# A change to a kernel

A Trainium2 kernel in raw Bass. Each change is traced through the code before it is run; then its result is given, and at the end why.

## The inputs

From the reference program:

~~~python
D_MODEL = 1024
BATCH = 1
SEQ = 512
DEPTH = 1
GRID_W = 64
CTX_LEN = 256
NORM_EPS = 1e-6
N_MOD = 6
NA_HEADS = 16
NA_HEAD_DIM = 64
NA_WIDTH = NA_HEADS * NA_HEAD_DIM
NA_KH = 8
NA_KW = 16
ROPE_BASE = 10000.0
SSD_WIDTH = 2 * D_MODEL
SSD_HEAD_DIM = 64
SSD_HEADS = SSD_WIDTH // SSD_HEAD_DIM
SSD_GROUPS = 4
SSD_STATE = 128
SSD_CONV = 5
SSD_CHUNK = 128
SSD_XBC = SSD_WIDTH + 2 * SSD_GROUPS * SSD_STATE
N_EXPERTS = 16
EXPERT_FF = 2048
EC_CAPACITY_FACTOR = 2
IN_COLS = 3 * NA_WIDTH + SSD_WIDTH + SSD_XBC + 2 * SSD_HEADS + 2 * D_MODEL
DEPTH_2 = 2
HEAD_DIM = 64
N_HEADS = D_MODEL // HEAD_DIM
N_HEADS_A = N_HEADS // 4
N_HEADS_B = N_HEADS // 4
N_HEADS_C = N_HEADS - N_HEADS_A - N_HEADS_B
WIDTH_A = N_HEADS_A * HEAD_DIM
WIDTH_B = N_HEADS_B * HEAD_DIM
WIDTH_C = N_HEADS_C * HEAD_DIM
DIFF_DIM = HEAD_DIM // 2
ROPE_THETA = 500000.0
ROPE_FRACTION = 4
Q_BLOCK = 128
MOBA_BLOCK = 256
MOBA_TOPK = 3
MOBA_Q_CHUNK = 32
SW_BLOCK = 128
CONV_WIDTH = 3
EPS = 1e-6
def setup_inputs(seed=0):
    out = dict(first_inputs(seed))
    for name, value in second_inputs(seed + 1).items():
        if name != "x":
            out[name + "_2"] = value
    return out
def setup_inputs(seed=0):
    import zlib
    import numpy as np
    out = dict(_drawn_inputs(seed))
    spreads = {}
    factors = {'norm_post_ffn': 7.358,
     'na_rpb': 8.0,
     'ssd_d_skip': 3.347,
     'g_mix_2': 3.477,
     'lambda_k1_2': 4.677,
     'lambda_q2_2': 3.232,
     'lambda_k2_2': 3.15,
     'g_diff_2': 5.768,
     'g_ffn_2': 3.087,
     'conv_b_2': 5.911,
     'g_final_2': 2.839}
    for name, (base, spread) in spreads.items():
        noise = np.random.default_rng([zlib.crc32(name.encode()), seed]).standard_normal(out[name].shape)
        drawn = base * np.exp(spread * noise) if base else spread * noise
        out[name] = jnp.asarray(drawn.astype(out[name].dtype))
    for name, factor in factors.items():
        out[name] = (out[name] * factor).astype(out[name].dtype)
    return out
~~~

## The kernel

This version passes the check below. Parts that the changes do not touch are left out, as marked.

~~~python
import itertools
import math
import numpy as np
import concourse.bass as bass
from concourse import mybir
from contextlib import ExitStack
F32 = mybir.dt.float32
I32 = mybir.dt.int32
ALU = mybir.AluOpType
ACT = mybir.ActivationFunctionType
AX = mybir.AxisListType
EPS = 1e-6
# ... lines 13 to 18 left out
    parts, at, n = [], {}, 0
# ... lines 20 to 22 left out
        at[name] = (n, n + a.shape[1])
# ... lines 24 to 26 left out
        at[group] = (sum(b - a for g, (a, b) in at.items() if len(g) == 1), n)
# ... lines 28 to 64 left out
        self.at, self.count, self.final = {}, {}, False
    def restart(self):
        self.count, self.final = {}, True
    def up(self, sem, *keys, by=1):
        v = self.count.get(id(sem), 0) + by
        self.count[id(sem)] = v
        for k in keys:
            assert self.at.setdefault(k, (sem, v)) == (sem, v), k
        return sem, by
    def now(self, sem, back=0):
        return sem, max(self.count.get(id(sem), 1) - back, 1)
# ... lines 76 to 92 left out
        self.n, self.taken, self.user, self.held = 0, {}, {}, set()
    def take(self, key, among=None):
        free = [k for k in among or range(len(self.bufs)) if k not in self.held]
        k = min(free, key=lambda k: self.taken.get(k, k - 100))
        self.n += 1
        before, self.taken[k], self.user[k], self.place[key] = self.user.get(k), self.n, key, k
        return self.bufs[k], before
    def hold(self, *keys):
        self.held.update(self.place[key] for key in keys)
    def let(self, *keys):
        for key in keys:
# ... lines 104 to 106 left out
    def of(self, key):
        return self.bufs[self.place.get(key, 0)]
# ... lines 109 to 139 left out
def build(nc, A, out):
    ctx = ExitStack()
    with ctx:
        arena = ctx.enter_context(nc.sbuf_tensor("arena", [128, 53200], F32))
        psum = ctx.enter_context(nc.psum_tensor("psum", [128, 4096], F32))
        sems = {}
        def S(name):
            if name not in sems:
                sems[name] = ctx.enter_context(nc.semaphore(name))
            return sems[name]
        M = Marks()
        up, at, now, mark = M.up, M.get, M.now, M.mark
# ... lines 152 to 157 left out
        def rep(ap, n):
            return ap.unsqueeze(1).to_broadcast([ap.shape[0], n, ap.shape[1]])
# ... lines 160 to 174 left out
        def con(name):
            return cplace[name]
        consts = place(at_["a"][1])
        csrc = con_load("a", consts)
        ident, ones, sel = con("ident"), con("ones"), con("sel")
        NW = 5
# ... lines 181 to 187 left out
        BASE = top[0]
# ... lines 189 to 193 left out
        PS = Pool([psum[:, 512 * i:512 * i + 512] for i in range(8)])
        PALL, PA, PG = list(range(8)), [3, 4, 5, 6, 7], [0, 1, 2]
# ... lines 196 to 201 left out
        slots = list(range(NW))
        def sp_block(sp, key, nk, n, src):
            buf, before = W.take(key, slots)
            if before:
                sp.wait_ge(*at("wfree", before))
            sp.dma_start(r3(buf[:, 0:nk * n], n), src).then_inc(*up(S(f"w_in{W.place[key]}"), ("wfull", key), by=16))
        def sp_cols(sp, nm, src, rows, c0, n, r0=0):
# ... lines 209 to 216 left out
        def open_bank(pe, key, pool):
            bank, before = PS.take(key, pool)
            if before:
                pe.wait_ge(*at("free", before))
            return bank
        def shaped(bank, l, r):
            return bank[0:math.prod(l.shape[1:]), 0:math.prod(r.shape[1:])]
        def pe_gemm(pe, nm, nkt, n, outs, stat, mov, pool, done):
            step = WSLOT // n
            for idx, i in enumerate(outs):
                b = open_bank(pe, (nm, i), pool)
                for kt in range(nkt):
                    if idx == 0 and kt % step == 0:
                        pe.wait_ge(*at("wfull", (nm, kt // step)))
                    w = wt(nm, kt, n)
                    l, r = stat(i, kt, w), mov(i, kt, w)
                    mm = pe.matmul(shaped(b, l, r), l, r, start=kt == 0, stop=kt == nkt - 1)
# ... lines 234 to 236 left out
                    if keys:
                        mm.then_inc(*up(S(done), *keys))
                yield
        def pe_turn(pe, key, pool, tiles, done):
            b = open_bank(pe, key, pool)
            for c, x in enumerate(tiles):
                k, m = x.shape[0], x.shape[1]
                t = pe.transpose(b[0:m, c * k:(c + 1) * k], x, ident[0:k, 0:k])
            t.then_inc(*up(S(done), ("full", key)))
# ... lines 246 to 287 left out
        rm, rx = small[:, 224:228], small[:, 228:232]
        ym, yx = small[:, 232:236], small[:, 236:240]
# ... lines 290 to 297 left out
        def dve_branch_root(dve, nm, i):
            dve_root(dve, ("ms", nm, 1, i), col(msum[0], i), col(msum[1], i), col(ym, i), ("ym", nm, i), col(rm, i), ("rm", nm, i))
        HALF = [slice(0, 512), slice(512, 1024)]
# ... lines 301 to 306 left out
        def act_tile_sums(act, nm, X, i, junk, halves=(0, 1)):
            for h in halves:
                act.wait_ge(*at("X", nm, i, h))
# ... lines 310 to 316 left out
        def dve_tile_rows(dve, nm, X, i, xn):
            dve_tile_root(dve, nm, i)
            dve.tensor_scalar(xn[:, i, 0:512], X[:, i, 0:512], rx[:, i:i + 1], None, ALU.mult).then_inc(*up(S("dve_xn"), ("xn", nm, i, 0)))
        def act_tile_rows(act, nm, X, i, xn):
            act.wait_ge(*at("rx", nm, i))
            act.activation(xn[:, i, 512:1024], X[:, i, 512:1024], ACT.Copy, bias=0.0, scale=rx[:, i:i + 1]).then_inc(*up(S("act_xn"), ("xn", nm, i, 1)))
        def pe_tile_turn(pe, nm, i, xn, pools):
            for h in range(2):
# ... lines 325 to 329 left out
                t.then_inc(*up(S("pe_turn"), ("full", key)))
# ... lines 331 to 353 left out
        HT = r3(sb(BASE, 6144), 768)
# ... lines 355 to 380 left out
        def pe_ada_product(pe, chunk, half):
            a = ("ada", chunk, half)
            b = open_bank(pe, a, PALL)
            for kt in range(8):
                if kt % 4 == 0:
                    pe.wait_ge(*at("wfull", (a, kt // 4)))
                g = kt % 3
                mm = pe.matmul(b[32 * g:32 * g + 32, :], cv3[:, kt, :], wt(a, kt, 512), start=kt < 3, stop=kt > 4)
                if kt % 4 == 3:
                    mm.then_inc(*up(S("pe_ada"), ("wfree", (a, kt // 4)), ("full", a) if kt == 7 else ("half", a)))
# ... lines 391 to 394 left out
        def pe_ada_cols(pe, chunk, half, r):
            b = open_bank(pe, ("cols", chunk, half), PALL)
            pe.wait_ge(*at("ada_r", ("ada", chunk, half)))
            for i in range(4):
                mm = pe.matmul(b[:, 2 * i:2 * i + 2], r[0:96, i * 128:(i + 1) * 128], sel[0:96, :], start=True, stop=True)
            mm.then_inc(*up(S("pe_ada"), ("full", ("cols", chunk, half))))
# ... lines 401 to 650 left out
        def pe_conv(pe, nm, i, pool):
            for part, a, z in ((1, 0, 512), (2, 512, 768)):
                b = open_bank(pe, (nm, i, part), pool)
                for kt in range(8):
                    if i == 0 and part == 1 and kt % 4 == 0:
                        pe.wait_ge(*at("wfull", (nm, kt // 4)))
                    if nm == "BF" and i == 0:
                        pe.wait_ge(*at("HT", *(("x", kt) if part == 1 else ("c", kt // 2))))
                    mm = pe.matmul(b[:, 0:z - a], wt(nm, kt, 512)[:, i * 128:(i + 1) * 128], HT[:, kt, a:z], start=kt == 0, stop=kt == 7)
# ... lines 660 to 662 left out
                mm.then_inc(*up(S("pe_conv"), *keys))
# ... lines 664 to 739 left out
        def pe_dt(pe):
            b = open_bank(pe, "dt", PALL)
            pe.wait_ge(*at("wfull", ("dt", 0)))
            w = r3(W.of(("dt", 0))[:, 0:512], 64)
            for i in range(6):
                for kt in range(8):
                    mm = pe.matmul(b[:, i * 64:(i + 1) * 64], HT[:, kt, i * 128:(i + 1) * 128], w[:, kt, :], start=kt == 0, stop=kt == 7)
            mm.then_inc(*up(S("pe_dt"), ("full", "dt"), ("wfree", ("dt", 0))))
# ... lines 748 to 753 left out
            pe.matmul(b[:, 192:384], con("uge"), a3[:, :, 32:64], start=True, stop=True).then_inc(*up(S("pe_dt"), ("full", "ac")))
            b = open_bank(pe, "atot", PALL)
            pe.matmul(b[:, 0:384], ones, d1, start=True, stop=True).then_inc(*up(S("pe_dt"), ("full", "atot")))
# ... lines 757 to 779 left out
        def dve_dt(dve):
# ... lines 781 to 784 left out
            dve.tensor_tensor(r3(dt, 64), r3(PS.of("dt")[:, 0:384], 64), rep(dtb, 6), ALU.add).then_inc(*up(v, ("free", "dt")))
# ... lines 786 to 803 left out
            dve.tensor_tensor(r3(d1, 64), r3(dt, 64), rep(nA, 6), ALU.mult).then_inc(*up(v, ("a",)))
# ... lines 805 to 808 left out
            dve.tensor_copy(ac3[:, :, 32:64], r3(b[:, 192:384], 32)).then_inc(*up(v, ("free", "ac"), ("ac",)))
# ... lines 810 to 814 left out
            dve.tensor_tensor(early, con("uge"), ident, ALU.subtract).then_inc(*up(v))
# ... lines 816 to 966 left out
        def pe_second(pe, g, n, pool):
# ... lines 968 to 975 left out
            for h in range(4):
                hh = 4 * hq + h
                mm = pe.matmul(y[:, hh * 64:hh * 64 + 64], r3(rows_of(n_of(g, n), 0), 128)[:, h, :], xs2[g % 2][:, c, hh * 64:hh * 64 + 64], start=True, stop=True)
            mm.then_inc(*up(S("pe_y"), ("yd", g, c, hq)))
# ... lines 980 to 1122 left out
        def dve_first(dve, g, n):
# ... lines 1124 to 1140 left out
            dve.copy_predicated(r3(rows_of(k, 0), 128), rep(early.bitcast(I32), 4), r3(rows_of(k, 1), 128)).then_inc(*up(S("dve_sel"), ("sel", g, n)))
# ... lines 1142 to 1180 left out
        def pool_first(pool, g, n):
# ... lines 1182 to 1184 left out
            pool.tensor_tensor(e, e, rep(CBB[c % 2], 4), ALU.mult).then_inc(*up(S("pool_M"), ("M", g, n)))
# ... lines 1186 to 1228 left out
        def pe_att_2(pe, J, pool):
            def scores(i, u):
                for c, (a, z) in enumerate(u.rows):
                    b = open_bank(pe, ("s2", J.id, i, c), pool)
# ... lines 1233 to 1237 left out
            def turn(i, u):
                for c, h in u.turns:
                    key = ("t2", J.id, i, c)
                    b = open_bank(pe, key, pool)
# ... lines 1242 to 1245 left out
            def values(i, u):
# ... lines 1247 to 1249 left out
                b = open_bank(pe, ("o2", J.id, p), pool)
# ... lines 1251 to 1259 left out
                for n, (dst, lhs, rhs) in enumerate(steps):
                    for h in range(2):
                        mm = pe.matmul(dst(b[64 * h:64 * h + 64, :]), lhs(h), rhs(h), start=n == 0, stop=n == len(steps) - 1)
                mm.then_inc(*up(S("pe_value"), ("full", ("o2", J.id, p))))
            def means(i, u):
                if u.last and u.two:
                    b = open_bank(pe, ("hm", J.id, u.pair), PG)
# ... lines 1267 to 1273 left out
        def act_att_2(act, J):
# ... lines 1275 to 1288 left out
            def outs(i, u):
# ... lines 1290 to 1295 left out
                elif u.last and p % 2:
# ... lines 1297 to 1383 left out
        def pe_rope_proj(pe, nm, i, src, key, pool):
            b = open_bank(pe, (key, "raw"), pool)
            if i == 0:
                pe.wait_ge(*at("wfull", (nm, 0)))
            for kt in range(8):
                mm = pe.matmul(b, wt(nm, kt, 256)[:, i * 128:(i + 1) * 128], src[:, kt, 0:512], start=kt == 0, stop=kt == 7)
            return mm
# ... lines 1391 to 1398 left out
        def dve_rope(dve, key, tmp, sin, half, dests, before=()):
# ... lines 1400 to 1437 left out
        mix = r3(sb(o + 4096, 2048), 1024)
# ... lines 1439 to 1444 left out
        nacos, nasin, near, edge = con("nacos"), con("nasin"), con("near"), con("edge")
# ... lines 1446 to 1452 left out
        class Near:
# ... lines 1454 to 1476 left out
            def values(self, u):
                V = nv2[u.n // 2]
                left = lambda j: lambda h: V[:, j, 64 * (4 * (u.n % 2) + 2 * u.r + h):64 * (4 * (u.n % 2) + 2 * u.r + h) + 64]
                pt = lambda a, n: lambda h: sb(PT1[h] + a, n)
                steps = [(lambda b: b, left(4 + e), pt(1024 + 512 * e, 512)) for e in range(2)]
                for g in (3, 2, 1):
                    q0 = 3 - g
                    steps.append((lambda b, q0=q0: b[:, 128 * q0:128 * q0 + 256], left(g),
                                  lambda h, q0=q0: r3(sb(PT1[h] + 128 * q0, 1280), 640)[:, :, 0:128]))
                steps.append((lambda b: b[:, 384:512], left(0), pt(384, 128)))
                steps.append((lambda b: b[:, 0:128], left(0), pt(512, 128)))
# ... lines 1488 to 1495 left out
            def pool_tables(self, pool, i):
                if i % 4 == 3 and i < 31:
                    pool_near_edge(pool, i // 4 + 1)
                elif i % 4 == 0 and i:
# ... lines 1500 to 1523 left out
        def pool_near_mid(pool, p):
            for c in range(2):
                if p:
                    pool.wait_ge(*at("max2", "na", 4 * p - 1, c))
                for e in range(2):
                    keys = [("near_tab", p, c, 1)] if e else []
                    pool.tensor_tensor(r3(ntab[c][1][:, 128 * e:128 * e + 128], 16), r3(braw[c], 32)[:, :, 16 * e:16 * e + 16],
                                       rep(near[:, 16 * e:16 * e + 16], 8), ALU.add).then_inc(*up(S("pool_near"), *keys))
# ... lines 1532 to 1538 left out
        def pe_na_qk(pe, n, pool):
            for r in range(4):
                nm, i = ("qk"[r // 2], n), r % 2
                mm = pe_rope_proj(pe, nm, i, HT, ("na", n, r), pool)
                mm.then_inc(*up(S("pe_qk"), ("full", (("na", n, r), "raw")), *([("wfree", (nm, 0))] if r == 1 else [])))
                if r > 1:
                    b = open_bank(pe, ("kc", n, i), pool)
                    for kt in range(8):
                        mm = pe.matmul(b[:, 0:256], wt(nm, kt, 256)[:, i * 128:(i + 1) * 128], HT[:, kt, 512:768], start=kt == 0, stop=kt == 7)
                    mm.then_inc(*up(S("pe_qk"), ("full", ("kc", n, i)), *([("wfree", (nm, 0))] if r == 3 else [])))
# ... lines 1549 to 1572 left out
        def wait_all(e, keys):
            for k in keys:
                e.wait_ge(*at(*k))
# ... lines 1576 to 1605 left out
        def dve_na_qk(dve, n, after=None):
# ... lines 1607 to 1609 left out
            for r in range(4):
                if r:
                    dve_na_rope(dve, n, r - 1)
                elif after is not None:
# ... lines 1614 to 1694 left out
        def pe_branch_na(pe):
            for half in range(2):
                if half:
                    run(pe_gates(pe, "n", 1, PALL))
# ... lines 1699 to 1701 left out
                run(pe_gemm(pe, ("bn", half), 8, 512, range(4), lambda i, kt, w: w[:, i * 128:(i + 1) * 128],
                            lambda i, kt, w: oT1[:, kt, :], PALL, "pe_branch"))
# ... lines 1704 to 1719 left out
        X = r3(sb(BASE, 4096), 1024)
        HTm = r3(sb(SB + 11264, 4096), 512)
        HT2 = r3(sb(PB, 4096), 512)
        def sp_out1(sp):
            for half in range(2):
                sp_cols(sp, ("wo1", half), A["w_out"], 1024, 512 * half, 512)
# ... lines 1726 to 1729 left out
        gam1 = sb(BASE + 4096, 1024)
        def pe_out1(pe):
            for j in range(8):
                pe.wait_ge(*at("uT", j))
            def banks_of(i):
                return [[PS.place[(("wo1", h), i)]] for h in range(2)]
            halves = [pe_gemm(pe, ("wo1", h), 8, 512, range(4), lambda i, kt, w: uT[:, kt, i * 128:(i + 1) * 128], lambda i, kt, w: w, PALL, "pe_out1")
                      for h in range(2)]
            for i in range(4):
# ... lines 1739 to 1742 left out
                if i:
                    pe_tile_turn(pe, "r1", i - 1, h2, banks_of(i - 1))
# ... lines 1745 to 1747 left out
            pe_tile_turn(pe, "r1", 3, h2, banks_of(3))
            pe_logits(pe, 3, banks_of(3))
        def act_out1(act):
            act.wait_ge(*at("branch_end"))
            act.dma_start(X, xT).then_inc(*up(S("X_io"), ("X_in",), by=16))
            for k in range(4):
                act.wait_ge(*at("gam", 2 if k < 2 else 5, k % 2))
            act.dma_start(gam1, gamD[0:1, :].rearrange("a n -> (a n)").partition_broadcast(128)).then_inc(*up(S("gain_in"), ("gam1",), by=16))
# ... lines 1756 to 1761 left out
            for i in range(4):
                for h in range(2):
                    act.wait_ge(*at("full", (("wo1", h), i)))
                    act_branch_half(act, "r1", h, i, PS.of((("wo1", h), i)), junk2)
                if i:
                    act_tile_cols(act, "r1", i - 1, 1, HTm, SC2, SH2)
                act_tile_sums(act, "r1", X, i, junk2)
                act_tile_rows(act, "r1", X, i, h2)
                act.dma_start(xD[:, i, :], X[:, i, :]).then_inc(*up(S("X_io"), *([("X_out",)] if i == 3 else []), by=16))
            act_tile_cols(act, "r1", 3, 1, HTm, SC2, SH2)
        def dve_out1(dve):
# ... lines 1773 to 1785 stand in the diff
                    dve_logits(dve, i - 2)
                dve_tile_rows(dve, "r1", X, i, h2)
            dve_logits(dve, 2)
            dve_tile_cols(dve, "r1", 3, 0, HTm, SC2, SH2)
            dve_logits(dve, 3)
        def pool_out1(pool):
            pool.memset(wr_, 0.0).then_inc(*up(S("pool_wr"), ("wr_0",)))
            pool.memset(small[:, 252:253], 0.0).then_inc(*up(S("pool_wr"), ("wr0",)))
# ... lines 1794 to 1798 left out
        MS = PB + 4 * WSLOT
        TS = DSLOT + 4 * WSLOT
        posf, kk_ = sb(MS, 512), sb(MS + 512, 512)
        posi = posf.bitcast(I32)
        aff = sb(MS + 1152, 64)
        slot, iota, m8, inv2 = sb(TS, 64), sb(TS + 64, 64), sb(TS + 128, 8), sb(TS + 136, 4)
# ... lines 1805 to 1809 left out
        def act_tables(act):
            act.wait_ge(*at("slot"))
            act.wait_ge(*at("xs", "r1", 3, 1))
# ... lines 1813 to 1828 left out
        def dve_angles(dve, n):
# ... lines 1830 to 1841 left out
            dve.tensor_scalar(kk_, ang, 1.0 / (2 * math.pi), 0.25 if turn else 0.0, ALU.mult, ALU.add).then_inc(*up(v))
            for step in (ALU.add, ALU.subtract):
                dve.wait_ge(*now(v))
                dve.tensor_scalar(kk_, kk_, MAGIC, None, step).then_inc(*up(v))
            for C in (C1, C2, C3):
                dve.wait_ge(*now(v))
                dve.scalar_tensor_tensor(out=ang, in0=kk_, scalar=-C, in1=ang, op0=ALU.mult, op1=ALU.add).then_inc(*up(v))
# ... lines 1849 to 1853 left out
        def dve_lambdas(dve):
# ... lines 1855 to 1860 left out
            dve.tensor_reduce(lamv[:, 0:4], r3(lam4[:, 0:128], 32), AX.X, ALU.add).then_inc(*up(v, ("lamsum",)))
# ... lines 1862 to 1865 left out
            for l in range(2):
                dve.tensor_scalar(lamv[:, 8 + l:9 + l], lamv[:, 8 + l:9 + l], -inits[l], None, ALU.add).then_inc(*up(v))
                dve.tensor_scalar(gd[:, l:l + 1], gd[:, l:l + 1], 1.0 - inits[l], None, ALU.mult).then_inc(*up(v))
            mark(("tables",), v)
        Pb, Pg = r3(sb(SB + 4096, 512), 128), r3(sb(SB + 4608, 512), 128)
        xgb, yob = r3(sb(SB, 1024), 128), sb(SB + 2048, 1024)
        PTm = [sb(SB + 1024 + 512 * i, 512) for i in range(2)]
        hidT = r3(sb(SB + 9216, 2048), 128)
# ... lines 1874 to 1880 stand in the diff
        def pe_logits(pe, i, pools):
            b = open_bank(pe, ("lgr", i), pools[0])
            if i == 0:
                pe.wait_ge(*at("wr"))
                pe.wait_ge(*at("sel16", 96))
            for h in range(2):
                pe.wait_ge(*at("HT", "r1", i, h))
            for kt in range(8):
                g = kt % 4
                mm = pe.matmul(b[32 * g:32 * g + 32, 0:128], r3(wr_, 32)[:, kt, :], HTm[:, kt, i * 128:(i + 1) * 128], start=kt < 4, stop=kt > 3)
            mm.then_inc(*up(S("pe_router"), ("full", ("lgr", i))))
            if i == 0:
                open_bank(pe, "logits", pools[1])
# ... lines 1894 to 1897 left out
        def pe_logit_rows(pe, i):
            pe.wait_ge(*at("logR", i))
            pe.matmul(PS.of("logits")[:, i * 16:(i + 1) * 16], logR[:, i * 128:(i + 1) * 128], sel16, start=True, stop=True).then_inc(
                *up(S("pe_router"), ("full", "logits") if i == 3 else ("logit", i)))
        def dve_logits(dve, i):
            key = ("lgr", i)
            dve.wait_ge(*at("full", key))
            dve.tensor_copy(logR[:, i * 128:(i + 1) * 128], PS.of(key)[:, 0:128]).then_inc(*up(S("dve_router"), ("free", key), ("logR", i)))
        def pe_router(pe):
            for i in range(4):
                if i == 0:
                    pe.wait_ge(*at("aff"))
# ... lines 1910 to 1917 stand in the diff
            for i in range(4):
                for hf_ in range(2):
                    act.wait_ge(*at("full", ("h2", i, hf_)))
                    act.activation(h2[:, i, hf_ * 512:hf_ * 512 + 512], PS.of(("h2", i, hf_)), ACT.Copy, bias=0.0, scale=1.0).then_inc(
                        *up(S("act_h2"), ("free", ("h2", i, hf_)), ("h2", i, hf_)))
        def dve_router(dve):
            v = S("dve_router")
            b = r3(PS.of("logits")[:, 0:64], 16)
            dve.wait_ge(*at("full", "logits"))
            dve.tensor_reduce(sv16[:, 0:4], b, AX.X, ALU.max).then_inc(*up(v))
            dve.wait_ge(*now(v))
            dve.tensor_tensor(r3(aff, 16), b, bc(sv16[:, 0:4], 16), ALU.subtract).then_inc(*up(v, ("free", "logits"), ("logmax",)))
            dve.wait_ge(*at("affe"))
            dve.tensor_reduce(sv16[:, 4:8], r3(aff, 16), AX.X, ALU.add).then_inc(*up(v))
            dve.wait_ge(*now(v))
            dve.reciprocal(sv16[:, 4:8], sv16[:, 4:8]).then_inc(*up(v))
# ... lines 1934 to 1955 stand in the diff
                dve.wait_ge(*at("full", ("xg", m - 1, 1)))
                dve.wait_ge(*at("Pg", m - 1, 3))
            for i in range(4):
                dve.tensor_tensor(r3(Pb[:, i, :], 64), bc(slot[:, i * 16 + 2 * m:i * 16 + 2 * m + 2], 64), rep(iota, 2),
                                  ALU.is_equal).then_inc(*up(S("dve_P"), ("Pm", m, i)))
        def pool_places(pool, m):
            if m:
                pool.wait_ge(*at("full", ("PT", m - 1)))
# ... lines 1964 to 1968 left out
        def pe_gather(pe, m, parts=(0, 1)):
            for q_ in parts:
                b = open_bank(pe, ("xg", m, q_), PALL)
                a, z = GATHER[q_]
                for kt in range(a, z):
                    for i in range(4):
# ... lines 1975 to 1978 left out
                        mm = pe.matmul(b[:, (kt - a) * 128:(kt - a + 1) * 128], h2[:, i, kt * 128:(kt + 1) * 128], Pb[:, i, :], start=i == 0, stop=i == 3)
                mm.then_inc(*up(S("pe_xg"), ("full", ("xg", m, q_))))
# ... lines 1981 to 1984 left out
            pe_turn(pe, ("PT", m), PALL, [Pg[:, i, :] for i in range(4)], "pe_turn")
# ... lines 1986 to 1999 left out
        def pe_scatter(pe, m):
# ... lines 2001 to 2003 left out
            for i in range(4):
                for n in range(2):
                    b = open_bank(pe, ("sc", m, i, n), PALL)
                    pe.matmul(b, PTm[m % 2][:, i * 128:(i + 1) * 128], yob[:, n * 512:n * 512 + 512], start=True, stop=True).then_inc(
                        *up(S("pe_sc"), ("full", ("sc", m, i, n))))
        def pe_last_sums(pe, tiles, pool):
            for i in tiles:
                for n in range(2):
                    b = open_bank(pe, ("sc", 7, i, n), pool)
# ... lines 2013 to 2027 left out
                        t = dve.tensor_copy(d, PS.of(key))
                    t.then_inc(*up(S("dve_sc"), ("free", key), ("moe", m, i, n)))
        def sp_once(sp, n):
            if n == 0:
                slots[:] = range(NW, NW + 8)
            elif n == 8:
                slots[:] = range(NW)
            elif n == 13:
                for h in range(2):
# ... lines 2037 to 2059 stand in the diff
            blocks = itertools.count()
            def block(key, src, r0, c0):
                if m == 0:
                    sp_once(sp, next(blocks))
                sp_block(sp, key, 2, 1024, src[r0:r0 + 256, c0:c0 + 1024].rearrange("(k p) n -> p k n", p=128))
            for s in range(2):
                for wn, w in (("g", A["w_exp_gate"]), ("u", A["w_exp_up"])):
                    for kb in range(4):
                        for j in range(2):
# ... lines 2069 to 2072 left out
        def pe_pair(pe, names, nkb, lhs, key):
            banks = [open_bank(pe, (key, n), PALL) for n in range(2)]
            for kb in range(nkb):
                for j in range(2):
                    pe.wait_ge(*at("wfull", (names[j], kb)))
                for k in range(2):
                    kt = 2 * kb + k
                    for n in range(2):
                        for j in range(2):
                            w = W.of((names[j], kb))[:, k * 1024 + n * 512:k * 1024 + n * 512 + 512]
                            mm = pe.matmul(banks[n][64 * j:64 * j + 64, :], lhs[:, kt, 64 * j:64 * j + 64], w, start=kt == 0, stop=kt == 2 * nkb - 1)
                            keys = [("wfree", (names[j], kb))] if k and n else []
                            if kt == 2 * nkb - 1 and j:
                                keys.append(("full", (key, n)))
                            if keys:
                                mm.then_inc(*up(S("pe_pair"), *keys))
                yield kb
        def pe_hidden_turn(pe, m, s):
            for n in range(2):
                pe.wait_ge(*at("hid", m, s, n))
                pe_turn(pe, ("hidT", m, s, n), PALL, [hidb[s][:, n * 512 + j * 128:n * 512 + (j + 1) * 128] for j in range(4)], "pe_turn")
        def pe_experts(pe, m):
            pe.wait_ge(*at("xgs", m, 0 if m else "a"))
            for s in range(2):
                for wn in ("g", "u"):
                    for kb in pe_pair(pe, [("e", m, s, wn, j) for j in range(2)], 4, xgb, ("hid", m, s, wn)):
# ... lines 2099 to 2101 left out
                        elif s == 0 and wn == "g" and kb == 1:
# ... lines 2103 to 2109 left out
            for kb in pe_pair(pe, [("d", m, j) for j in range(2)], 8, hidT, ("yo", m)):
# ... lines 2111 to 2117 left out
                elif kb == 5:
                    pe_last_sums(pe, range(3), [k for k in PALL if k not in [PS.place[(("yo", 7), n)] for n in range(2)]])
# ... lines 2120 to 2171 left out
        junkm = [hidb[0][:, HALF[h]] for h in range(2)]
        def pe_moe_end(pe):
# ... lines 2174 to 2177 left out
            pe_last_sums(pe, (3,), PALL)
            pe_last_scatter(pe, (3,))
        def act_moe_end(act):
            act.dma_start(gcon, gsrc).then_inc(*up(S("con_in"), ("gcon",), by=16))
            act.preload_act_table_set(LNEXP)
            for i in range(6):
# ... lines 2184 to 2187 left out
                if 0 < i < 5:
                    act_tile_sums(act, "r2", X, i - 1, junkm)
                    act_tile_rows(act, "r2", X, i - 1, h2)
                if i > 1:
                    act_tile_cols(act, "r2", i - 2, 1, HT2, attn_scale(0), None)
        def dve_moe_end(dve):
            dve.wait_ge(*at("gam2"))
            for i in range(6):
                if i < 4:
                    dve_branch_root(dve, "r2", i)
                    for h in range(2):
                        key = ("sc", 7, i, h)
                        dve.scalar_tensor_tensor(out=moe[:, i, HALF[h]], in0=PS.of(key), scalar=rm[:, i:i + 1], in1=gam2[:, HALF[h]], op0=ALU.mult,
                                                 op1=ALU.mult).then_inc(*up(S("dve_res"), ("free", key), ("mg", "r2", i, h)))
                        if i == 3:
                            if h == 0:
                                dve.wait_ge(*at("X_back", i))
                            dve.wait_ge(*now(S("dve_res")))
                            dve.tensor_tensor(X[:, i, HALF[h]], X[:, i, HALF[h]], moe[:, i, HALF[h]], ALU.add).then_inc(*up(S("dve_res"), ("X", "r2", i, h)))
                if 0 < i < 5:
                    dve_tile_rows(dve, "r2", X, i - 1, h2)
                if i > 1:
                    dve_tile_cols(dve, "r2", i - 2, 0, HT2, attn_scale(0), None)
        def pool_moe_end(pool):
            for i in range(3):
                pool.wait_ge(*at("X_back", i))
                for h in range(2):
                    pool.wait_ge(*at("mg", "r2", i, h))
                    pool.tensor_tensor(X[:, i, HALF[h]], X[:, i, HALF[h]], moe[:, i, HALF[h]], ALU.add).then_inc(*up(S("pool_res"), ("X", "r2", i, h)))
# ... lines 2217 to 2261 left out
        def pe_qk_2(pe, L, n, pool):
            for r in range(4):
                nm, i = (("q2", "k2")[r // 2], L, n), r % 2
                mm = pe_rope_proj(pe, nm, i, HT2, rope2(L, n, r), pool)
                mm.then_inc(*up(S("pe_qk"), ("full", (rope2(L, n, r), "raw")), *([("wfree", (nm, 0))] if i else [])))
# ... lines 2267 to 2320 left out
        def pe_first_2(pe, L, nm, v, tiles):
# ... lines 2322 to 2325 left out
            if tiles[-1] == 3:
                run(v)
                run(pe_qk_2(pe, L, 0, PALL))
        def pe_first_of_0(pe):
            v = pe_v_2(pe, 0, 0, PALL)
            for i in range(5):
                if i < 4:
                    pe_tile_turn(pe, "r2", i, h2, (PALL, PALL))
# ... lines 2334 to 2345 left out
        class Causal:
# ... lines 2347 to 2360 left out
            def table(self, u, c):
                return con("dilated" if u.n > 1 else "causal")[:, 384 - 128 * u.qt:512]
# ... lines 2363 to 2370 left out
            def values(self, u):
                V = sets2[u.n % 2][2]
# ... lines 2373 to 2394 left out
        def dve_out_2(dve, L):
            for half in range(2):
                for i in range(4):
                    key, d = (("wo", L, 0, half), i), X[:, i, HALF[half]]
# ... lines 2399 to 2401 left out
        def pe_last_out_2(pe, L):
            for j in (6, 7):
                pe.wait_ge(*at("oT2", L, j))
            for i in range(4):
                for half in range(2):
                    nm = ("wo", L, 6, half)
                    b = open_bank(pe, (nm, i), PALL)
                    if i == 0:
                        pe.wait_ge(*at("wfull", (nm, 0)))
                    for kt in range(2):
                        mm = pe.matmul(b, oT2[:, 6 + kt, i * 128:(i + 1) * 128], wt(nm, kt, 512), start=kt == 0, stop=kt == 1)
                    mm.then_inc(*up(S("pe_out2"), ("full", (nm, i)), *([("wfree", (nm, 0))] if i == 3 else [])))
                if i > 1:
                    pe_tile_turn(pe, ("f", L), i - 2, xnb, (PALL, PALL))
            mark(("attn_end", L), S("pe_out2"))
        def act_last_out_2(act, L):
            nm = ("f", L)
            for i in range(6):
                if i > 1:
                    act_tile_cols(act, nm, i - 2, 1, HT2, mlp_scale(L), None)
                if i < 4:
                    act_tile_sums(act, nm, X, i, junk3)
                if 0 < i < 5:
                    act_tile_rows(act, nm, X, i - 1, xnb)
        def dve_last_out_2(dve, L):
            nm = ("f", L)
            for i in range(6):
                if i < 4:
                    for half in range(2):
                        key, d = (("wo", L, 6, half), i), X[:, i, HALF[half]]
                        dve.wait_ge(*at("full", key))
                        dve.wait_ge(*at("Xo", L, half, i))
                        dve.tensor_tensor(d, PS.of(key), d, ALU.add).then_inc(*up(S("dve_X"), ("free", key), ("X", nm, i, half)))
                if i > 1:
                    dve_tile_cols(dve, nm, i - 2, 0, HT2, mlp_scale(L), None)
                if 0 < i < 5:
                    dve_tile_rows(dve, nm, X, i - 1, xnb)
# ... lines 2439 to 2443 left out
        def sp_mlp(sp, L):
            Wu = A["w_up_2"][L]
            for s in range(11):
                for kg in range(2):
                    key = (("up", L, s), kg)
                    buf, before = W.take(key, slots)
                    if before:
                        sp.wait_ge(*at("wfree", before))
                    for v in range(2):
                        sp.dma_start(r3(buf, 512)[:, :, 256 * v:256 * v + 256],
                                     Wu[kg * 512:kg * 512 + 512, 2816 * v + 256 * s:2816 * v + 256 * s + 256].rearrange("(k p) n -> p k n", p=128)).then_inc(
                            *up(S(f"w_in{W.place[key]}"), ("wfull", key) if v else ("whalf", key), by=16))
            for half in range(2):
                sp_cols(sp, ("dn", L, half), A["w_down_2"][L], 2816, 512 * half, 512)
        def pe_mlp(pe, L):
            pe_up_first(pe, L)
            for s in range(1, 11):
                run(pe_gemm(pe, ("up", L, s), 8, 512, range(4), lambda i, kt, w: w[:, i * 128:(i + 1) * 128], lambda i, kt, w: HT2[:, kt, :], PALL, "pe_up"))
            nm = ("dn", L, 0)
            banks = [open_bank(pe, (nm, i), PALL) for i in range(4)]
            for g in range(6):
                nk = 4 if g < 5 else 2
                pe.wait_ge(*at("wfull", (nm, g)))
                pe.wait_ge(*at("act", L, min(4 * g + 3, 21)))
                for i in range(4):
                    for kt in range(4 * g, 4 * g + nk):
                        mm = pe.matmul(banks[i], actT[:, kt, i * 128:(i + 1) * 128], wt(nm, kt, 512), start=kt == 0, stop=kt == 21)
                    keys = [("full", (nm, i))] if g == 5 else []
                    if i == 3:
                        keys.append(("wfree", (nm, g)))
                    if keys:
                        mm.then_inc(*up(S("pe_down"), *keys))
        def pe_up_first(pe, L):
            nm = ("up", L, 0)
            banks = [open_bank(pe, (nm, i), PALL) for i in range(4)]
            for t in range(2):
                for i in range(4):
                    if t == 0 and 0 < i < 3:
                        pe_tile_turn(pe, ("f", L), i + 1, xnb, (PALL, PALL))
                    for kt in range(8):
                        if i == 0 and kt % 4 == 0:
                            if t == 0:
                                pe.wait_ge(*at("wfull", (nm, kt // 4)))
                            for x in (2 * t, 2 * t + 1):
                                pe.wait_ge(*at("HT", ("f", L), x, kt // 4))
                        mm = pe.matmul(banks[i][:, 256 * t:256 * t + 256], wt(nm, kt, 512)[:, i * 128:(i + 1) * 128], HT2[:, kt, 256 * t:256 * t + 256],
                                       start=kt == 0, stop=kt == 7)
                        keys = [("wfree", (nm, kt // 4))] if t and i == 3 and kt % 4 == 3 else []
                        if t and kt == 7:
                            keys.append(("full", (nm, i)))
                        if keys:
                            mm.then_inc(*up(S("pe_up"), *keys))
        def pe_down_tile(pe, L, i):
            nm = ("dn", L, 1)
            b = open_bank(pe, (nm, i), PALL)
            for kt in range(22):
                if i == 0 and kt % 4 == 0:
                    pe.wait_ge(*at("wfull", (nm, kt // 4)))
                mm = pe.matmul(b, actT[:, kt, i * 128:(i + 1) * 128], wt(nm, kt, 512), start=kt == 0, stop=kt == 21)
                keys = [("full", (nm, i))] if kt == 21 else []
                if i == 3 and (kt % 4 == 3 or kt == 21):
                    keys.append(("wfree", (nm, kt // 4)))
                if keys:
                    mm.then_inc(*up(S("pe_down"), *keys))
# ... lines 2508 to 2511 left out
        def act_mlp(act, L):
            for n, (s, i) in enumerate(UPS):
# ... lines 2514 to 2517 left out
                elif n == 0:
# ... lines 2519 to 2550 left out
        def dve_down(dve, L, half, i, nm):
            key, d = (("dn", L, half), i), X[:, i, HALF[half]]
            dve.wait_ge(*at("full", key))
            dve.tensor_tensor(d, PS.of(key), d, ALU.add).then_inc(*up(S("dve_X"), ("free", key), ("X", nm, i, half)))
        def pe_between(pe):
            nm, v = ("a", 1), pe_v_2(pe, 1, 0, PALL)
            for i in range(4):
                pe_down_tile(pe, 0, i)
                if i:
                    pe_tile_turn(pe, nm, i - 1, xnb, (PALL, PALL))
            pe_first_2(pe, 1, nm, v, (0, 1))
            pe_tile_turn(pe, nm, 3, xnb, (PALL, PALL))
            pe_first_2(pe, 1, nm, v, (2, 3))
        def act_between(act):
            nm = ("a", 1)
            act.preload_act_table_set(LNEXP)
            for i in range(4):
                act_tile_sums(act, nm, X, i, junk3, (0,))
            for i in range(4):
                act_tile_sums(act, nm, X, i, junk3, (1,))
                act_tile_rows(act, nm, X, i, xnb)
# ... lines 2572 to 2577 left out
        def dve_between(dve):
# ... lines 2579 to 2581 left out
            for i in range(4):
                dve_down(dve, 0, 1, i, nm)
                dve_tile_rows(dve, nm, X, i, xnb)
# ... lines 2585 to 2592 left out
        def act_end(act):
            act.preload_act_table_set(LNEXP)
            for half in range(2):
                for i in range(4):
                    act_tile_sums(act, "end", X, i, junk3, (half,))
# ... lines 2598 to 2608 left out
        def sp_end(sp):
            for i in range(4):
                for h in range(2):
                    sp.wait_ge(*at("ob", i, h))
                    sp.dma_start(out[0, i * 128:(i + 1) * 128, HALF[h]], ob[:, i, HALF[h]]).then_inc(*up(S("out_done"), ("out", i, h), by=16))
# ... lines 2614 to 2779 left out
    consts, at = shape_constants()
# ... lines 2781 to 2791 left out
~~~

## The check

Each version is built for the chip and then run in the instruction-level simulator with its race detector on. The run must end, and the outputs must be finite and agree with the reference within bounds. A version can fail by a data race, a semaphore race, a deadlock, NaN or inf, wrong values, a read of memory that it has not written, or a refusal by the build. The simulator fills memory that was never written with NaN and refuses most reads of bytes that still belong to an earlier tile.

## Change 1, to the kernel above

~~~diff
--- before.py
+++ after.py
@@ -1773,13 +1773,15 @@
             dve.wait_ge(*at("gam1"))
             dve.wait_ge(*at("X_in"))
             for i in range(4):
-                dve_branch_root(dve, "r1", i)
                 for h in range(2):
                     key = (("wo1", h), i)
-                    dve.scalar_tensor_tensor(out=mix[:, i % 2, HALF[h]], in0=PS.of(key), scalar=rm[:, i:i + 1], in1=gam1[:, HALF[h]], op0=ALU.mult,
-                                             op1=ALU.mult).then_inc(*up(S("dve_res"), ("free", key), ("mg", "r1", i, h)))
-                    dve.wait_ge(*now(S("dve_res")))
-                    dve.tensor_tensor(X[:, i, HALF[h]], X[:, i, HALF[h]], mix[:, i % 2, HALF[h]], ALU.add).then_inc(*up(S("dve_res"), ("X", "r1", i, h)))
+                    dve.wait_ge(*at("ms", "r1", h, i))
+                    dve.tensor_tensor(mix[:, i % 2, HALF[h]], PS.of(key), gam1[:, HALF[h]], ALU.mult).then_inc(*up(S("dve_res"), ("mg", "r1", i, h)))
+                dve_branch_root(dve, "r1", i)
+                dve.wait_ge(*now(S("dve_res")))
+                for h in range(2):
+                    dve.scalar_tensor_tensor(out=X[:, i, HALF[h]], in0=mix[:, i % 2, HALF[h]], scalar=rm[:, i:i + 1], in1=X[:, i, HALF[h]], op0=ALU.mult,
+                                             op1=ALU.add).then_inc(*up(S("dve_res"), ("free", (("wo1", h), i)), ("X", "r1", i, h)))
                 if i:
                     dve_tile_cols(dve, "r1", i - 1, 0, HTm, SC2, SH2)
                 if i > 1:
@@ -1874,7 +1876,7 @@
         hidb = [sb(DSLOT - 1024, 1024), sb(SB + 3072, 1024)]
         fsrc = con_load("f", iota)
         ytmp = mix.rearrange("p a b -> p (a b)")
-        wrk, slotT = ytmp[:, 0:512], ytmp[:, 512:1024]
+        wrk, taken = kk_, slot
         sv16 = small[:, 144:160]
         gam2 = h2.rearrange("p a b -> p (a b)")[:, 0:1024]
         logR = sb(MS, 512)
@@ -1910,8 +1912,14 @@
                     pe_turn(pe, "affT", PALL, [aff[:, k * 16:(k + 1) * 16] for k in range(4)], "pe_router")
                 for hf_ in range(2):
                     pe_turn(pe, ("h2", i, hf_), PALL, [HTm[:, hf_ * 4 + j, i * 128:(i + 1) * 128] for j in range(4)], "pe_turn")
-            pe.wait_ge(*at("slotT"))
-            pe_turn(pe, "slot", PALL, [slotT[0:16, i * 128:(i + 1) * 128] for i in range(4)], "pe_router")
+            pe.wait_ge(*at("taken"))
+            pe_turn(pe, "takenT", PALL, [wrk[0:16, i * 128:(i + 1) * 128] for i in range(4)], "pe_router")
+            b = open_bank(pe, "slot", PALL)
+            pe.wait_ge(*at("ones"))
+            pe.matmul(b[:, 0:64], con("ule"), taken, start=True, stop=False)
+            for i in range(3):
+                mm = pe.matmul(b[:, 16 * i + 16:64], ones, rep(taken[:, 16 * i:16 * i + 16], 3 - i), start=False, stop=i == 2)
+            mm.then_inc(*up(S("pe_router"), ("full", "slot")))
         def act_router(act):
             act.wait_ge(*at("logmax"))
             act.activation(aff, aff, ACT.Exp, bias=0.0, scale=1.0).then_inc(*up(S("act_router"), ("affe",)))
@@ -1934,22 +1942,19 @@
             dve.wait_ge(*now(v))
             dve.tensor_tensor(r3(aff, 16), r3(aff, 16), bc(sv16[:, 4:8], 16), ALU.mult).then_inc(*up(v, ("aff",)))
             dve.wait_ge(*at("full", "affT"))
-            dve.tensor_copy(wrk[0:16, :], PS.of("affT")[0:16, :]).then_inc(*up(v, ("free", "affT")))
             for n in range(8):
+                left = wrk[0:16, :] if n else PS.of("affT")[0:16, :]
+                if n:
+                    dve.wait_ge(*now(v))
+                dve.max(m8[0:16, :], left).then_inc(*up(v))
                 dve.wait_ge(*now(v))
-                dve.max(m8[0:16, :], wrk[0:16, :]).then_inc(*up(v))
-                dve.wait_ge(*now(v))
-                dve.match_replace(wrk[0:16, :], m8[0:16, :], wrk[0:16, :], -1.0).then_inc(*up(v))
-            dve.wait_ge(*now(v))
-            dve.tensor_scalar(wrk[0:16, :], wrk[0:16, :], 0.0, None, ALU.is_lt).then_inc(*up(v))
-            dve.wait_ge(*now(v))
-            dve.tensor_tensor_scan(slotT[0:16, :], wrk[0:16, :], wrk[0:16, :], 0.0, ALU.add, ALU.max).then_inc(*up(v))
-            dve.wait_ge(*now(v))
-            dve.tensor_tensor(slotT[0:16, :], slotT[0:16, :], wrk[0:16, :], ALU.mult).then_inc(*up(v, ("slotT",)))
+                dve.match_replace(wrk[0:16, :], m8[0:16, :], left, -1.0).then_inc(*up(v, *([("taken",)] if n == 7 else [] if n else [("free", "affT")])))
             dve.wait_ge(*at("iota"))
             dve.tensor_scalar(iota, iota, 1.0, None, ALU.add).then_inc(*up(v))
+            dve.wait_ge(*at("full", "takenT"))
+            dve.tensor_scalar(taken, PS.of("takenT")[:, 0:64], 0.0, None, ALU.is_lt).then_inc(*up(v, ("free", "takenT"), ("ones",)))
             dve.wait_ge(*at("full", "slot"))
-            dve.tensor_copy(slot, PS.of("slot")[:, 0:64]).then_inc(*up(v, ("free", "slot"), ("slot",)))
+            dve.tensor_tensor(slot, PS.of("slot")[:, 0:64], taken, ALU.mult).then_inc(*up(v, ("free", "slot"), ("slot",)))
             dve.wait_ge(*now(v))
         def dve_places(dve, m):
             if m:
@@ -2037,23 +2042,22 @@
                     sp.wait_ge(*at("full", (("wo1", h), 3)))
                 slots[:] = [NW + 8]
             elif n == 14:
-                wait_all(sp, [("mg", "r1", 3, 1), ("yx", "r1", 3)])
+                wait_all(sp, [("X", "r1", 3, 1), ("yx", "r1", 3)])
                 slots[:] = [NW + 9]
             elif n == 15:
+                slots[:] = [NW + 14]
+            elif n == 16:
                 sp.wait_ge(*at("X_out"))
                 wait_all(sp, [("xn", "r1", 3, 0), ("xn", "r1", 3, 1)])
                 slots[:] = [NW + 12, NW + 13]
-            elif n == 17:
+            elif n == 18:
                 sp.wait_ge(*at("full", ("h2", 3, 1)))
                 slots[:] = [NW + 10, NW + 11]
-            elif n == 19:
-                sp.wait_ge(*at("full", "slot"))
-                slots[:] = [NW + 14]
             elif n == 20:
                 slots[:] = range(NW + 8)
         def act_X_back(act):
-            for key in ((("e", 0, 0, "u", 1), 3), (("e", 0, 1, "g", 0), 0), (("d", 7, 0), 7)):
-                act.wait_ge(*at("wfull" if key[0][1] else "wfree", key))
+            for key in ((("e", 0, 1, "g", 0), 0), (("e", 0, 1, "g", 1), 0), (("d", 7, 0), 7)):
+                act.wait_ge(*at("wfull" if key[0][0] == "d" else "wfree", key))
             for i in range(4):
                 act.dma_start(X[:, i, :], xD[:, i, :]).then_inc(*up(S(f"x_in{i}"), ("X_back", i), by=16))
         def sp_experts(sp, m):
~~~

### Trace

1. Diff in order.
   - `dve_out1`: `mix` becomes PSUM × `gam1`, with a wait on `("ms","r1",h,i)`. The `rm` scale moves into the X update, which now carries `("free",(("wo1",h),i))`.
   - Names: `wrk` becomes `kk_` (MS+512, 512 words), and `taken` aliases `slot` (TS, 64 words). `slotT` is gone.
   - `pe_router`: turn of `wrk` into bank `takenT`, then four matmuls into bank `slot`.
   - `dve_router`: the first `max`/`match_replace` read PSUM, the scan is removed, and the threshold and the multiply now come after the turn.
   - `sp_once`: n=14 waits on X, NW+14 moves from n=19 to n=15, and the pairs shift to 16/17 and 18/19.
   - `act_X_back`: new keys and a new test.

2. `dve_out1`, trip i=0. For h=0 the wait on `("ms","r1",0,0)` comes before the PSUM read. ACT waited for `full` and read that bank for the sum, so the wait gives both data and bank separation. ACT may still read the h=1 bank, which is another bank, and DVE waits for its own `ms` there. Is the key with h=0 marked? The body of `act_branch_half` is left out; it takes `h`, and the root waits on `("ms", nm, 1, i)`, so the key evidently carries h.

3. The X update reads `mix`, `rm` and `X`. `dve.wait_ge(*now(S("dve_res")))` stands after both `mix` writes, so its value covers both. The root's body is left out, but the old code used `rm` as a scalar directly after the same call, as `dve_moe_end` still does, so the added instructions take no wait away from it. Algebra: (P·gam1)·rm + X equals the old sum up to rounding.

4. Could the later `free` starve PE? The four row tiles use 2 banks each, 8 in all. `pe_tile_turn(i-1)` reuses the banks of tile i-1, and its data already require X of tile i-1. The `free` comes with that same X update, so no cycle arises. The trip i=3 is alike. `mix[:, i % 2]` is rewritten two trips later by the engine that read it, after further `dve_res` waits.

5. `dve_router`, n=0: `max` on `PS.of("affT")[0:16,:]` after `("full","affT")`. VectorE may read PSUM at any dtype, and the Trainium skill's PSUM page allows one PSUM tensor input, exempting the load/match-replace pair from the count. `match_replace` writes all 512 columns of `wrk[0:16]`, so no unwritten bytes are read at n=1. For n=0 the key list is `("free","affT")`; for n=1..6 it is empty; for n=7 it is `("taken",)`. Each `max` and each replace with n>0 has a `now(v)` wait in front. 8 trips × 8 values = 64 = 512·2/16.

6. Banks in `pe_router`: affT plus eight h2 turns is nine takes over eight banks, so the last h2 turn may wait for `("free","affT")`. That needs only DVE's n=0 steps, which depend on `affT` alone. `takenT` and `slot` then take banks that ACT's h2 copies free. No cycle.

7. The turn: each x is [16,128], so k=16, m=128 and the output is `b[0:128, 16c:16c+16]`, 64 columns in all. The reader takes `[:, 0:64]`. `wrk` is complete by `at("taken")`. Softmax values are not negative and the mark is -1, so `is_lt 0` gives 1 exactly at the chosen tokens.

8. The matmuls: the first has `start=True` over columns 0:64, clearing the bank's bits and setting those of 0:64. The rest have `start=False`:
   - i=0: output 16:64 (48 wide), rhs 3×16.
   - i=1: output 32:64 (32 wide), rhs 2×16.
   - i=2: output 48:64 (16 wide), rhs 1×16.

   The widths match, and the set bits make each of these accumulate. Tile 3 gets totals 0, 1 and 2; tile 1 gets total 0. With `ule[k,m]` = 1 for k≤m the first term is the inclusive prefix, giving 1-based places like the old scan. A 3-D rhs into a 2-D output already occurs at `pe.matmul(b[:, 192:384], con("uge"), a3[:, :, 32:64], ...)`.

9. Does `con("ule")` exist, and is it still resident here? The constant list is left out. Its counterpart `uge` serves heads 32:64 of the two-direction cumulative sum, and heads 0:32 need the opposite triangle, so the name is very likely there. Whether its group stays in the space of `ones` and `ident` is not printed. This point remains open.

10. `taken` in `slot`: DVE writes it after `("full","takenT")` and marks `("ones",)`. PE waits on that before the first matmul. DVE overwrites it with the product only after `("full","slot")`, attached to the last matmul, and matmuls complete in program order. The product's read of `taken` comes after its write through the same chain. Later readers wait on `("slot",)`, which sits on the product.

11. DVE now waits for `iota` before the threshold, so PE's slot sum depends on that load. The issuer is left out; nothing printed makes it wait for the slot sum.

12. `kk_` as `wrk`: `logR` ends at MS+512 and `aff` begins at MS+1152, so there is no overlap. `dve_angles` rewrites `kk_` on DVE, and DVE has by then waited for `("full","takenT")`, PE's last read. Hidden tenants such as `wr_` would have been read before `("full","logits")`, which DVE awaited earlier.

13. `sp_once`: indices 0–7 use eight slots, 8–12 five, 13 NW+8, 14 NW+9, 15 NW+14, 16/17 NW+12/13, 18/19 NW+10/11, 20 onward the common range. The old guard `("full","slot")` fits NW+14 lying over `mix` (2048 words, one slot), where `slotT` lived. The slot addresses are left out. The last `mix` read is now the X update of tile 3, and SP waits on `("X","r1",3,1)` at n=14, before n=15 is issued. The `("yx","r1",3)` wait there also covers ACT's scratch use in the sums. No printed user of `ytmp` remains afterwards.

14. `act_X_back`: block index = 16s + 8(wn) + 2kb + j. Index 16 is `(("e",0,1,"g",0),0)` and 17 is `(("e",0,1,"g",1),0)`, exactly the new keys. The test `key[0][0] == "d"` gives `wfree` for both and `wfull` for `("d",7,0)`, as intended. The `X_out` and `xn` waits moved with the pair to n=16, and the `h2` wait moved to n=18.

15. Forecast. No fault follows from the printed lines. The riskiest new access is the weight load into NW+14 at n=15, closed by `wait_all(sp, [("X", "r1", 3, 1), ("yx", "r1", 3)])` one block earlier. The remaining doubt is the residency of `ule`, which would show as wrong values. A pass is expected.

Verdict before the run: it passes the check (chance of passing: 84 in 100).

### Result

The version passed the check. It also gave the right result on a Trainium2 chip.

## Why change 1 passed

A near version failed with a data race:

~~~text
PsumBankConflict: PSUM bank conflict (core 0): DVE READ(psum) and the earlier Activation READ(psum) both use PSUM bank 7, partitions 0-31, and nothing orders them: the earlier instruction is Activation instruction #778 and engine DVE is only synchronized with Activation instructions through #773.
Prior Instruction I-17529 : ACT Activation wait:S[pe_out1]>=1 out=[dt.float32@arena_set+17074:[[53200, 128], [1, 512]], dt.float32@arena_set+11906:[[53200, 128], [1, 1]]] in=[dt.float32@psum_set+3584:[[4096, 128], [1, 512]], 0, 0.03125, 0] func=ActivationFunctionType.Square  update:S[act_half]++1
[cut]
~~~

From that version to this one:

~~~diff
--- before.py
+++ after.py
@@ -1776,5 +1776,5 @@
                 for h in range(2):
                     key = (("wo1", h), i)
-                    dve.wait_ge(*at("full", key))
+                    dve.wait_ge(*at("ms", "r1", h, i))
                     dve.tensor_tensor(mix[:, i % 2, HALF[h]], PS.of(key), gam1[:, HALF[h]], ALU.mult).then_inc(*up(S("dve_res"), ("mg", "r1", i, h)))
                 dve_branch_root(dve, "r1", i)
@@ -1877,5 +1877,5 @@
         fsrc = con_load("f", iota)
         ytmp = mix.rearrange("p a b -> p (a b)")
-        wrk, taken = ytmp[:, 0:512], ytmp[:, 512:576]
+        wrk, taken = kk_, slot
         sv16 = small[:, 144:160]
         gam2 = h2.rearrange("p a b -> p (a b)")[:, 0:1024]
~~~

The change moves DVE's first read of each `("wo1", h)` bank ahead of `dve_branch_root`, whose `("ms", nm, 1, i)` input had kept DVE behind ACT's Square on the branch halves. In the replacement, `dve.wait_ge(*at("ms", "r1", h, i))` does that work for each half. ACT waits for `full` before it squares the bank, so the one wait covers PE's write and ACT's read.

The near version had `dve.wait_ge(*at("full", key))` there. That ordered DVE after PE only. Its message shows an ACT Square, waiting on `S[pe_out1]>=1` and reading `psum_set+3584`, which is bank 7 (3584/512). DVE reads the same bank, synchronized only through #773, not #778. The DVE instruction is not named. It is likely the `mix` product for tile 0, half 0.

The rule comes from the message and from the PSUM page of the Trainium skill: two engines on one bank and quadrant collide even when both only read. On the chip that page measured wrong data and status 1004. No chip run of the near version is shown.

The near version also kept `wrk` and `taken` in `ytmp`, that is in `mix`. A weight load would likely reach that space at n == 15. Its slot address is not printed, and no message shows this fault. Here `wrk, taken = kk_, slot` takes both out of `mix`.

The trace in hindsight. The forecast was right. Step 2 decided it: the `ms` wait gives data and bank separation for each half. Step 13 covers the other differing line by showing that `mix` has no reader after tile 3's X update. Recounted and correct: 9 bank takes, 64 places, widths 48/32/16, block indices 16 and 17. Step 15 ranked the NW+14 load above the PSUM read, which is where the near run broke. The pass settles step 9's doubt that `ule` exists and is resident. Among the steps resting on left-out lines or a guess are 2 (which key `act_branch_half` marks), 3 (the root's body), 9, 11 (who loads `iota`), 12 (call order and other tenants of `kk_`) and 13 (slot addresses).

To carry over. When a PSUM read moves ahead of a call that waited on another engine's result, check that its new wait covers that engine's reads of the bank as well as the matmul's write. When a buffer is released to loads earlier, check that no later scratch still lives in it.
